# A change to a kernel

A Trainium2 kernel in Tile. Each change is traced through the code before it is run; then its result is given, and at the end why.

## The inputs

From the reference program:

~~~python
D_MODEL = 1024
BATCH = 1
SEQ = 256
DEPTH = 2
PLE_DIM = 256
N_EVEN = (DEPTH + 1) // 2
N_ODD = DEPTH // 2
DA_HEADS = 4
DA_HEAD_DIM = 64
DA_V_DIM = 2 * DA_HEAD_DIM
DA_QK_WIDTH = DA_HEADS * 2 * DA_HEAD_DIM
DA_WIDTH = DA_HEADS * DA_V_DIM
ROPE_THETA = 500000.0
ROT_DIM = DA_HEAD_DIM // 4
Q_BLOCK = 128
SC_WIDTH = 512
SC_WIDTH_CONV = 3
EVEN_IN_WIDTH = 3 * DA_QK_WIDTH // 2 * 2 // 2 * 0 + DA_QK_WIDTH * 2 + DA_WIDTH + 3 * SC_WIDTH
GM_WIDTH = D_MODEL
GM_GROUPS = 8
GM_GROUP_CH = GM_WIDTH // GM_GROUPS
GM_CHUNK = 128
D_FF = 2816
N_EXPERTS = 8
TOP_K = 2
MOE_BLOCK = 256
RMS_EPS = 1e-6
LN_EPS = 1e-5
kernel_name = "hybrid_diffattn_shortconv_gmlp_moe_ple"
_drawn_inputs = setup_inputs
def setup_inputs(seed: int = 0) -> dict:
    key = jax.random.key(seed)
    ks = list(jax.random.split(key, 40))
    cnt = [0]
    def nk():
        cnt[0] += 1
        return ks[cnt[0] - 1]
    def nrm(shape, scale):
        return scale * jax.random.normal(nk(), shape, jnp.float32)
    def gain(shape):
        return 1.0 + nrm(shape, 0.05)
    x = nrm((BATCH, SEQ, D_MODEL), 1.0)
    p = nrm((DEPTH, BATCH, SEQ, PLE_DIM), 1.0)
    positions = (jax.random.randint(nk(), (BATCH, 1), 0, 1024, jnp.int32)
                 + jnp.arange(SEQ, dtype=jnp.int32)[None, :])
    dsc = D_MODEL ** -0.5
    return {
        "x": x,
        "p": p,
        "positions": positions,
        "ln_mix": gain((DEPTH, D_MODEL)),
        "ln_ffn": gain((DEPTH, D_MODEL)),
        "ln_ple": gain((DEPTH, D_MODEL)),
        "a_w_in": nrm((N_EVEN, D_MODEL, EVEN_IN_WIDTH), dsc),
        "a_lambda": nrm((N_EVEN, 4, DA_HEAD_DIM), 0.1),
        "a_subln": gain((N_EVEN, DA_V_DIM)),
        "a_conv_w": nrm((N_EVEN, SC_WIDTH, SC_WIDTH_CONV), SC_WIDTH_CONV ** -0.5),
        "a_w_out": nrm((N_EVEN, DA_WIDTH + SC_WIDTH, D_MODEL), (DA_WIDTH + SC_WIDTH) ** -0.5),
        "ffn_w1": nrm((N_EVEN, D_MODEL, D_FF), dsc),
        "ffn_w3": nrm((N_EVEN, D_MODEL, D_FF), dsc),
        "ffn_w2": nrm((N_EVEN, D_FF, D_MODEL), D_FF ** -0.5),
        "c_w_in": nrm((N_ODD, D_MODEL, 2 * GM_WIDTH), dsc),
        "c_ln_g": gain((N_ODD, GM_WIDTH)),
        "c_ln_b": nrm((N_ODD, GM_WIDTH), 0.02),
        "c_w_s": nrm((N_ODD, GM_GROUPS, GM_CHUNK, GM_CHUNK), GM_CHUNK ** -0.5),
        "c_b_s": 1.0 + nrm((N_ODD, GM_GROUPS, GM_CHUNK), 0.1),
        "c_w_out": nrm((N_ODD, GM_WIDTH, D_MODEL), GM_WIDTH ** -0.5),
        "router_w": nrm((N_ODD, D_MODEL, N_EXPERTS), dsc),
        "moe_w1": nrm((N_ODD, N_EXPERTS, D_MODEL, D_FF), dsc),
        "moe_w3": nrm((N_ODD, N_EXPERTS, D_MODEL, D_FF), dsc),
        "moe_w2": nrm((N_ODD, N_EXPERTS, D_FF, D_MODEL), D_FF ** -0.5),
        "ple_gate": nrm((DEPTH, D_MODEL, D_MODEL), dsc),
        "ple_proj": nrm((DEPTH, PLE_DIM, D_MODEL), PLE_DIM ** -0.5),
        "final_norm": gain((D_MODEL,)),
    }
def setup_inputs(seed=0):
    import zlib
    import numpy as np
    out = dict(_drawn_inputs(seed))
    spreads = {}
    factors = {'ln_ple': 3.459, 'c_ln_b': 4.948, 'c_ln_g': 3.056}
    for name, (base, spread) in spreads.items():
        noise = np.random.default_rng([zlib.crc32(name.encode()), seed]).standard_normal(out[name].shape)
        drawn = base * np.exp(spread * noise) if base else spread * noise
        out[name] = jnp.asarray(drawn.astype(out[name].dtype))
    for name, factor in factors.items():
        out[name] = (out[name] * factor).astype(out[name].dtype)
    return out
~~~

## The kernel

This version passes the check below. Parts that the changes do not touch are left out, as marked.

~~~python
import math
from contextlib import ExitStack
import numpy as np
import concourse.bass as bass
import concourse.tile as tile
from concourse import mybir
from concourse._compat import with_exitstack
F32 = mybir.dt.float32
F32R = mybir.dt.float32r
BF = mybir.dt.bfloat16
I32 = mybir.dt.int32
U32 = mybir.dt.uint32
ET = mybir.EngineType
AF = mybir.ActivationFunctionType
ALU = mybir.AluOpType
AX = mybir.AxisListType
PSUM = bass.MemoryType.PSUM
P = 128
D = 1024
F = 2816
NE = 8
CAP = 128
SLICES = [384] * 6 + [256] * 2
SOFF = [sum(SLICES[:i]) for i in range(len(SLICES))]
NSL = len(SLICES)
RAWC = 3072
CVC = 1536
RAWA, RAWB = 4, 3
CVA, CVB = 4, 1
PARTS = [[(0, 512), (512, 512)], [(1024, 512), (1536, 512)], [(2048, 384), (2432, 384)]]
NPT = len(PARTS)
def first_of(s):
    return PARTS[s][0][0]
def wide(s):
    return sum(w for _, w in PARTS[s])
class Stream:
    def __init__(self, nc, raws, cvs, cols=RAWC, fixed=None):
        self.nc, self.raws, self.cvs, self.cols, self.fixed = nc, raws, cvs, cols, fixed
        self.specs, self.loaded, self.n_load = [], [], 0
        self.chunks, self.ready, self.n_conv = [], [], 0
        self.cur, self.pos, self.n_use = None, 0, 0
        self.spare = {}
        self.base, self.ahead, self.parts, self.stop = 0, len(cvs), 1, None
    def add(self, parts, lens):
        i = len(self.specs)
        self.specs.append(parts)
        off = 0
        for n in lens:
            self.chunks.append((i, off, n))
            off += n
    def rows(self, units, cut=0):
        total = sum(u[3] for u in units)
        room = total % self.cols or self.cols
        i = 0
        while i < len(units):
            j, n = i, 0
            while j < len(units) and n < room:
                n += units[j][3]
                j += 1
            assert n == room
            parts, off, a = [], 0, i
            while a < j:
                b = a + 1
                while b < j and units[b][0] is units[a][0] and units[b][2:] == units[a][2:] \
                        and units[b][1] == units[b - 1][1] + 1:
                    b += 1
                w, k, c0, n1 = units[a]
                src = w[k * P:(k + b - a) * P, c0:c0 + n1].rearrange("(k p) f -> p k f", p=P)
                parts.append((off, n1, b - a, src))
                off += n1 * (b - a)
                a = b
            m, q, u = -(-room // CVC), room // 512, 512
            if cut and j == len(units):
                m = cut
            if room % 512:
                q, u = room // 384, 384
            self.add(parts, [(q // m + (x < q % m)) * u for x in range(m)])
            i, room = j, self.cols
    def slab(self, w, s):
        n = SLICES[s]
        kk = min(8, self.cols // n)
        for k in range(0, 8, kk):
            src = w[k * P:(k + kk) * P, SOFF[s]:SOFF[s] + n].rearrange("(k p) f -> p k f", p=P)
            self.add([(0, n, kk, src)], [4 * n, 4 * n] if kk == 8 else [kk * n])
    def prefetch(self, most=99):
        depth = len(self.fixed[0]) if self.fixed else sum(n for _, n in self.raws)
        while self.n_load < len(self.specs):
            if self.n_load in self.spare:
                self.loaded.append((self.n_load, self.spare[self.n_load]))
                self.n_load += 1
                continue
            if sum(i not in self.spare for i, _ in self.loaded) >= min(depth, most):
                return
            if self.fixed:
                t = self.fixed[0][self.n_load % depth]
            else:
                q = (self.n_load - self.base - sum(self.base <= i < self.n_load for i in self.spare)) % depth
                pool = self.raws[0][0] if q < self.raws[0][1] else self.raws[1][0]
                t = pool.tile([P, RAWC], F32, tag="raw", name="raw")
            for off, w, m, src in self.specs[self.n_load]:
                self.nc.sync.dma_start(t[:, off:off + w * m].rearrange("p (k f) -> p k f", k=m), src)
            self.loaded.append((self.n_load, [(0, t)]))
            self.n_load += 1
    def set_aside(self, ti, tiles):
        (off, w, m, src), = self.specs[ti]
        assert off == 0 and m == len(tiles)
        for i, t in enumerate(tiles):
            self.nc.sync.dma_start(t, src[:, i])
        self.spare[ti] = [(i * w, t) for i, t in enumerate(tiles)]
    def convert(self):
        while self.n_conv < min(self.stop or len(self.chunks), self.n_use + self.ahead):
# ... lines 112 to 114 left out
            base, raw = [u for u in raw if u[0] <= off][-1]
            if self.fixed:
                hi, lo = self.fixed[1]
            else:
                cp = self.cvs[self.n_conv % len(self.cvs)]
                hi = cp.tile([P, CVC], F32R, tag="whi", name="whi")
                lo = cp.tile([P, CVC], F32R, tag="wlo", name="wlo")
            m = self.parts if n % (256 * self.parts) == 0 else 1
            for i in range(m):
                a, b = n * i // m, n * (i + 1) // m
# ... lines 125 to 127 left out
            self.n_conv += 1
            if self.n_conv == len(self.chunks) or self.chunks[self.n_conv][0] != ti:
                self.loaded.pop(0)
                self.prefetch()
    def take(self, n):
        if self.cur is None or self.pos == self.cur[2]:
            self.convert()
            self.cur, self.pos = self.ready.pop(0), 0
            self.n_use += 1
        hi, lo, m = self.cur
        o = self.pos
        self.pos += n
        assert self.pos <= m
        return hi[:, o:o + n], lo[:, o:o + n]
@with_exitstack
def decoder_trunk(ctx: ExitStack, tc: tile.TileContext, x, p, positions, ln_mix, ln_ffn, ln_ple, a_w_in,
                  a_lambda, a_subln, a_conv_w, a_w_out, ffn_w1, ffn_w3, ffn_w2, c_w_in, c_ln_g, c_ln_b,
                  c_w_s, c_b_s, c_w_out, router_w, moe_w1, moe_w3, moe_w2, ple_gate, ple_proj, final_norm,
                  out, stop=None):
    nc = tc.nc
    V, S, T, G = nc.vector, nc.scalar, nc.tensor, nc.gpsimd
    cst = ctx.enter_context(tc.tile_pool(name="cst", bufs=1))
    smp = ctx.enter_context(tc.tile_pool(name="smp", bufs=4))
    ohp = ctx.enter_context(tc.tile_pool(name="ohp", bufs=2))
    sop = ctx.enter_context(tc.tile_pool(name="sop", bufs=1))
    psp = ctx.enter_context(tc.tile_pool(name="psp", bufs=4, space=PSUM))
    rawp = ctx.enter_context(tc.tile_pool(name="rawp", bufs=RAWA))
    cvp = ctx.enter_context(tc.tile_pool(name="cvp", bufs=CVA))
    t4p = ctx.enter_context(tc.tile_pool(name="t4p", bufs=12))
    scope = ExitStack()
    ctx.enter_context(scope)
    cvp2 = scope.enter_context(tc.tile_pool(name="cvp2", bufs=CVB)) if CVB else None
    big = [scope.enter_context(tc.tile_pool(name="t4b", bufs=8))]
    fixed = {}
    def t4(shape=(P, 1024), dt=F32, name="t4"):
        if name in fixed:
            return fixed[name]
        return t4p.tile(list(shape), dt, tag="t4", name=name)
    def tb4(shape=(P, 1024), dt=F32, name="tb4"):
        if big[0] is None:
            return t4(shape, dt, name)
        return big[0].tile(list(shape), dt, tag="tb4", name=name)
    def bank(name="bank", g="B"):
        return psp.tile([P, 512], F32, tag="bank" + g, name=name)
    def sm(n=1, dt=F32, name="s"):
        return smp.tile([P, n], dt, tag=f"s{n}{dt}", name=name)
    def bcast(src, n, off=0):
        return bass.AP(tensor=src.tensor, offset=src.offset + off, ap=[[0, P], [1, n]])
    h = cst.tile([P, 2, D], F32, name="h")
    xs = x[0].rearrange("(t p) d -> p t d", p=P)
    def gain(src, i, eng=nc.gpsimd):
        t = t4(name="gain")
        eng.dma_start(t, bcast(src, D, i * D))
        return t
    g_row = t4(name="grow")
    nc.sync.dma_start(g_row[0:1], ln_mix[0:1])
    for sl in (slice(0, 512), slice(512, 1024)):
        nc.sync.dma_start(h[:, 0, sl], xs[:, 0, sl])
    st = Stream(nc, [(rawp, RAWA)], [cvp] * CVA + [cvp2] * CVB)
    wi = a_w_in[0]
    CQK, CV, CB, CC, CH = 0, 1024, 1536, 2048, 2560
    st.rows([(wi, 0, CQK, 1024)])
    st.rows([(wi, k, CQK, 1024) for k in range(1, 8)] + [(wi, k, c, 512) for c in (CV, CC, CH, CB) for k in range(8)])
    wo = a_w_out[0]
    st.rows([(wo, k, 0, 1024) for k in (4, 5, 6, 7, 0, 1, 2, 3)])
    pp0, pg0, ci, co = ple_proj[0], ple_gate[0], c_w_in[0], c_w_out[0]
    pp1, pg1 = ple_proj[1], ple_gate[1]
    st.rows([(pp0, k, 0, 1024) for k in range(2)])
    for s in range(NSL):
        st.slab(ffn_w1[0], s)
        st.slab(ffn_w3[0], s)
    w2f = ffn_w2[0]
    st.rows([(w2f, k, 0, 1024) for k in range(22)])
    st.rows([(pg0, k, 0, 1024) for k in range(8)])
    for c in (1024, 0):
        st.rows([(ci, k, c, 1024) for k in range(8)])
    st.rows([(co, k, 0, 1024) for k in range(8)])
    steps = [(e, s) for e in range(NE) for s in range(NPT)]
    m1 = [moe_w1[0, e] for e in range(NE)]
    m3 = [moe_w3[0, e] for e in range(NE)]
    m2 = [moe_w2[0, e] for e in range(NE)]
    beside = []
    def up_rows(e, s):
        return [(w, k, first_of(s), wide(s)) for w in (m1[e], m3[e]) for k in range(8)]
    def down_rows(e, s, n=D):
        return [(m2[e], first_of(s) // P + j, c, n) for c in range(0, D, n) for j in range(wide(s) // P)]
    def add_steps():
        st.rows(up_rows(0, 0))
        for e in range(NE):
            st.rows(up_rows(e, 1) + down_rows(e, 0), 0 if e else 3)
            if not e:
                beside.append(len(st.specs) - 1)
            st.rows(up_rows(e, 2))
            if e < NE - 1:
                st.rows(down_rows(e, 1) + up_rows(e + 1, 0))
                st.rows(down_rows(e, 2))
            else:
                st.rows(down_rows(e, 1))
                st.rows(down_rows(e, 2, 512))
    def add_again(stream, e):
        def one(w, k, c, n):
            stream.add([(0, n, 1, w[k * P:(k + 1) * P, c:c + n].rearrange("(k p) f -> p k f", p=P))], [n])
        for s in range(NPT + 1):
            if s < NPT:
                for w in (m1[e], m3[e]):
                    for k in range(8):
                        for c, n in PARTS[s]:
                            one(w, k, c, n)
            if s:
                for j in range(wide(s - 1) // P):
                    for c in (0, 512):
                        one(m2[e], first_of(s - 1) // P + j, c, 512)
    moe_tile, moe_chunk = len(st.specs), len(st.chunks)
    add_steps()
    st.parts = 2
    st.rows([(pp1, k, 0, 1024) for k in range(2)])
    st.rows([(pg1, k, 0, 1024) for k in range(8)])
    st.prefetch(1)
    nc.sync.dma_start(h[:, 1], xs[:, 1])
    st.prefetch(2)
    pos_i = cst.tile([P, 2], I32, name="pos_i")
    nc.sync.dma_start(pos_i, positions.rearrange("o (t p) -> p (o t)", p=P))
    lam_in = cst.tile([P, 256], F32, name="lam_in")
    nc.sync.dma_start(lam_in, bcast(a_lambda, 256))
    subl = cst.tile([P, 1], F32, name="subl")
    nc.sync.dma_start(subl, a_subln.rearrange("o p -> p o"))
    cw = cst.tile([P, 4, 3], F32, name="cw")
    nc.sync.dma_start(cw, a_conv_w[0].rearrange("(j p) w -> p j w", p=P))
    rw = cst.tile([P, 8, NE], F32, name="rw")
    nc.sync.dma_start(rw, router_w[0].rearrange("(k p) e -> p k e", p=P))
    st.prefetch()
    jp = t4((P, P), name="jp")
    G.iota(jp, pattern=[[1, P]], base=0, channel_multiplier=-1, allow_small_or_imprecise_dtypes=True)
    iota = cst.tile([P, P], F32, name="iota")
    G.iota(iota, pattern=[[1, P]], base=0, channel_multiplier=0, allow_small_or_imprecise_dtypes=True)
    ident = cst.tile([P, P], F32, name="ident")
    V.tensor_scalar(ident, jp, 0.0, None, op0=ALU.is_equal)
    before = cst.tile([P, P], BF, name="before")
    V.tensor_scalar(before, jp, 0.0, None, op0=ALU.is_gt)
    identb = cst.tile([P, P], BF, name="identb")
    V.tensor_scalar(identb, jp, 0.0, None, op0=ALU.is_equal)
    maskb = cst.tile([P, P], BF, name="maskb")
    V.tensor_scalar(maskb, jp, 0.0, -1e30, op0=ALU.is_gt, op1=ALU.mult)
    onesf = t4((1, P), name="onesf")
    V.memset(onesf, 1.0)
    rbc = cst.tile([P, 256], F32, name="rbc")
    ones = cst.tile([P, P], BF, name="ones")
    V.memset(ones, 1.0)
    mhalf = cst.tile([P, 4], F32, name="mhalf")
    V.memset(mhalf, -0.5)
    euler = cst.tile([P, 1], F32, name="euler")
    V.memset(euler, math.e)
    def rstd_of(ms, eps, m=1, more=()):
        v = sm(m, name="var")
        G.tensor_scalar(v, ms, eps, None, op0=ALU.add)
        for part in more:
            G.tensor_add(v, v, part)
        r = smp.tile([P, m], F32, tag=f"r{m}", name="rstd")
        G.tensor_tensor(r, v, mhalf[:, :m], op=ALU.pow)
        return r
    def halves():
        return [slice(0, 512), slice(512, 1024)]
    class Tr:
        def __init__(self, name, nb=8, small=0):
            nt = (nb + 3) // 4
            al = [tb4] * (nt - small) + [t4] * small
            self.h = [f((P, 4, 256), F32R, name + "h") for f in al]
            self.l = [f((P, 4, 256), F32R, name + "l") for f in al]
        def hi(self, k, tb=None):
            a = self.h[k // 4][:, k % 4]
            return a if tb is None else a[:, tb * P:(tb + 1) * P]
        def lo(self, k, tb=None):
            a = self.l[k // 4][:, k % 4]
            return a if tb is None else a[:, tb * P:(tb + 1) * P]
    hot = [False]
    def urgent(f):
        def run(*a, **k):
            if not hot[0]:
                return f(*a, **k)
            with tc.high_priority(150):
                return f(*a, **k)
        return run
    @urgent
    def mean_sq(tb, dst):
        ms = sm(2, name="ms")
        for i, sl in enumerate(halves()):
            S.activation(dst[:, sl], h[:, tb, sl], AF.Square, scale=D ** -0.5, accum_out=ms[:, i:i + 1])
        return rstd_of(ms[:, 0:1], 1e-6, 1, [ms[:, 1:2]])
    @urgent
    def gained(tb, g, dst):
        for i, sl in enumerate(halves()):
            V.tensor_mul(dst[:, sl], h[:, tb, sl], g[i] if isinstance(g, list) else g[:, sl])
    def rstds():
        junk = t4(name="sq")
        return [mean_sq(tb, junk) for tb in range(2)]
    def across(r):
        b = bank("rb")
        for tb in range(2):
            T.transpose(b[:, tb * P:(tb + 1) * P], r[tb].to_broadcast([P, P]), ident)
        S.activation(rbc, b[:, :256], AF.Copy)
    def on2(o, a, n=2):
        V.tensor_mul(o, a.rearrange("p (a c) -> p a c", c=256), rbc[:, None, :].to_broadcast([P, n, 256]))
    @urgent
    def transpose_split(tr, src, tb, nblk=8):
        for q in range(nblk // 4):
            b = bank("tp")
            for j in range(4):
                c = (q * 4 + j) * P
                T.transpose(b[:, j * P:(j + 1) * P], src[:, c:c + P], ident)
            bv = b.rearrange("p (a c) -> p a c", a=4)
            hi = tr.h[q][:, :, tb * P:(tb + 1) * P]
            S.activation(hi, bv, AF.Copy)
            V.tensor_sub(tr.l[q][:, :, tb * P:(tb + 1) * P], bv, hi.bitcast(F32))
    def norm_T(g, name, mid=None):
        tr, extra = Tr(name), None
        for tb in range(2):
            hg = t4(name="hg")
            gained(tb, g, hg)
            transpose_split(tr, hg, tb)
            if tb == 0 and mid:
                extra = mid()
        r = rstds()
        return (tr, r, extra) if mid else (tr, r)
    def mm3(o, ah, al, bh, bl, first, last, **kw):
        T.matmul(o, ah, bh, start=first, stop=False, **kw)
        T.matmul(o, ah, bl, start=False, stop=False, **kw)
        T.matmul(o, al, bh, start=False, stop=last, **kw)
    def lin_tok(tr, ks, banks, first=0, last=0, done=None, cuts=(((0, 512), (512, 512)),) * 2):
        todo = [(i, k, hf) for i, k in enumerate(ks) for hf in range(2)]
        n, npc = len(ks), 2 * len(ks)
        groups = ([todo[:first]] if first else []) + [[t] for t in todo[first:npc - last]] \
            + ([todo[npc - last:]] if last else [])
        for gi, grp in enumerate(groups):
            ws = [st.take(512) for _ in grp]
            end = gi == len(groups) - 1
            for tb in range(2):
                for ci, (c0, w) in enumerate(cuts[tb]):
                    o, b = slice(c0 % 512, c0 % 512 + w), banks[tb][ci][:, :w]
                    for (i, k, f), (wh, wl) in zip(grp, ws):
                        if f == c0 // 512:
                            mm3(b, tr.hi(k, tb), tr.lo(k, tb), wh[:, o], wl[:, o], i == 0, i == n - 1)
                    if end and done:
                        done(tb, slice(c0, c0 + w), b)
    def feat_piece(tr, k, wh, wl, nb, banks, col0, first, last):
        for j in range(nb):
            c = col0 + j * 256
            o = banks[c // 512][:, c % 512:c % 512 + 256]
            a, b = wh[:, j * P:(j + 1) * P], wl[:, j * P:(j + 1) * P]
            kw = dict(skip_group_check=True)
            T.matmul(o, a, tr.hi(k), start=first and c % 512 == 0, stop=False, **kw)
            T.matmul(o, a, tr.lo(k), start=False, stop=False, **kw)
            T.matmul(o, b, tr.hi(k), start=False, stop=last, **kw)
    def residual(r=None):
        @urgent
        def done(tb, sl, b):
            hs = h[:, tb, sl]
            if r is None:
                V.tensor_add(hs, b, hs)
            else:
                V.scalar_tensor_tensor(hs, b, r[tb], hs, op0=ALU.mult, op1=ALU.add)
        return done
    def load_p(i):
        pt = t4((P, 2, 256), name="pin")
        nc.gpsimd.dma_start(pt, p[i, 0].rearrange("(t p) d -> p t d", p=P))
        return pt
    def ple_t(pt):
        pT = t4((P, 2, 2, 256), F32R, "pT")
        b = bank("pT")
        for tb in range(2):
            for j in range(2):
                T.transpose(b[:, j * 256 + tb * P:j * 256 + (tb + 1) * P], pt[:, tb, j * P:(j + 1) * P], ident)
        bv = b.rearrange("p (a c) -> p a c", a=2)
        S.activation(pT[:, 0], bv, AF.Copy)
        V.tensor_sub(pT[:, 1], bv, pT[:, 0].bitcast(F32))
        return pT
    def ple_p(pT, grp="B"):
        pps = [t4(name="pps") for _ in range(2)]
        ws = [[st.take(512) for _ in range(2)] for _ in range(2)]
        for tb in range(2):
            ts = slice(tb * P, (tb + 1) * P)
            for hf in range(2):
                b = bank("pp", grp)
                for k in range(2):
                    mm3(b, pT[:, 0, k, ts], pT[:, 1, k, ts], *ws[k][hf], k == 0, k == 1)
                S.activation(pps[tb][:, hf * 512:(hf + 1) * 512], b, AF.Copy)
        return pps
    def finish():
        for tb in range(2):
            nc.sync.dma_start(out[0].rearrange("(t p) d -> p t d", p=P)[:, tb], h[:, tb])
    gb = [bank("gb") for _ in range(2)]
    for b, sl in zip(gb, halves()):
        T.matmul(b, onesf, g_row[0:1, sl], start=True, stop=True)
    hT, r_mix0 = norm_T(gb, "hT")
    across(r_mix0)
    r8 = cst.tile([P, 2], F32, name="r8")
# ... lines 423 to 434 left out
    posf = cst.tile([P, 2], F32, name="posf")
    V.tensor_copy(posf, pos_i)
    ang = cst.tile([P, 2, 8], F32, name="ang")
# ... lines 438 to 440 left out
    kk = cst.tile([P, 2, 8], F32, name="kk")
    MAGIC = 12582912.0
# ... lines 443 to 450 left out
    sin = cst.tile([P, 2, 8], F32, name="sin")
    cos = cst.tile([P, 2, 8], F32, name="cos")
# ... lines 453 to 456 left out
    lam = cst.tile([P, 1], F32, name="lam")
    ls = cst.tile([P, 2], F32, name="ls")
# ... lines 459 to 465 left out
    nlam = cst.tile([P, 1], F32, name="nlam")
# ... lines 467 to 493 left out
    sums = [cst.tile([P, 2, 4], F32, name=f"sums{i}") for i in range(2)]
    def attn_unit(qb, hd):
        n = (qb + 1) * P
        sc = [bank("sc") for _ in range(2)]
        for c in range(2):
            T.matmul(sc[c][:, qb * P:n], identb, maskb, start=True, stop=False, skip_group_check=True)
            T.matmul(sc[c][:, :n], qT[c * 64:(c + 1) * 64, hd, qb * P:(qb + 1) * P],
                     kT[c * 64:(c + 1) * 64, hd, :n], start=False, stop=True, skip_group_check=True)
        nm = sm(2, name="nm")
        su = sums[qb][:, :, hd:hd + 1]
        e = t4((P, 3, 256), name="e")
        for c in range(2):
            V.tensor_reduce(nm[:, c:c + 1], sc[c][:, :n], axis=AX.X, op=ALU.max, negate=True)
        for c in range(2):
            S.activation(e[:, c, :n], sc[c][:, :n], AF.Exp, bias=nm[:, c:c + 1], accum_out=su[:, c])
        lr = sm(2, name="lr")
        V.reciprocal(lr[:, 0:1], su[:, 1])
# ... lines 511 to 516 left out
    def attn_pv(qb):
        o = bank("pv")
        for hd in range(4):
            for kb in range(qb + 1):
                T.matmul(o[:, hd * P:(hd + 1) * P], wT[qb][:, hd, kb * P:(kb + 1) * P],
                         vv[:, kb, hd * P:(hd + 1) * P], start=hd == 0 and kb == 0, stop=kb == qb,
                         skip_group_check=True)
        r0 = sm(4, name="r0")
# ... lines 525 to 545 left out
    def attn():
        yield from attn_pre()
        for qb in range(2):
            for hd in range(4):
                attn_unit(qb, hd)
                yield
        for qb in range(2):
            attn_pv(qb)
            yield
    ag = attn()
    def hook():
        next(ag, None)
# ... lines 558 to 566 left out
    def feat512(evac):
        bks = [bank("fp", "A") for _ in range(2)]
        for k in range(8):
            wh, wl = st.take(512)
            feat_piece(hT, k, wh, wl, 4, bks, 0, k == 0, k == 7)
            if k % 2:
                hook()
        for i in range(2):
            evac(i, bks[i])
    def half(t, i):
        return t[:, 2 * i:2 * i + 2].rearrange("p a c -> p (a c)")
    cg = t4((P, 4, 256), name="cg")
    cv = t4((P, 4, 256), name="cv")
    def c_in(i, b):
        on2(cg[:, 2 * i:2 * i + 2], b)
    def conv_in(i, b):
        V.tensor_mul(half(cg, i), b, half(cg, i))
        on2(cg[:, 2 * i:2 * i + 2], half(cg, i))
        for j in (2 * i, 2 * i + 1):
            V.tensor_scalar(cv[:, j], cg[:, j], cw[:, j, 2:3], None, op0=ALU.mult)
            V.scalar_tensor_tensor(cv[:, j, 1:], cg[:, j, :255], cw[:, j, 1:2], cv[:, j, 1:],
                                   op0=ALU.mult, op1=ALU.add)
            V.scalar_tensor_tensor(cv[:, j, 2:], cg[:, j, :254], cw[:, j, 0:1], cv[:, j, 2:],
                                   op0=ALU.mult, op1=ALU.add)
        on2(cv[:, 2 * i:2 * i + 2], half(cv, i))
    def conv_out(i, b):
        V.tensor_mul(half(cv, i), b, half(cv, i))
        S.activation(half(cat.h[1], i), half(cv, i), AF.Copy)
        V.tensor_sub(half(cat.l[1], i), half(cv, i), half(cat.h[1], i).bitcast(F32))
# ... lines 596 to 598 left out
    for _ in ag:
# ... lines 600 to 606 left out
    def ple(g, pps, pT=None, gf=None):
        if pT is not None:
            hT, r, pps = norm_T(g, "hT", lambda: ple_p(pT))
        else:
            hT, r = norm_T(g, "hT")
        bk = [[bank("pg", "A") for _ in range(2)] for _ in range(2)]
        gts = [t4(name="gate") for _ in range(2)]
        parts, fs = [[], []], [None, None]
        @urgent
        def done(tb, sl, b):
            gt = gts[tb][:, sl]
            S.activation(gt, b, AF.Sigmoid, scale=r[tb])
            V.tensor_mul(gt, gt, pps[tb][:, sl])
            V.tensor_add(h[:, tb, sl], h[:, tb, sl], gt)
            if gf is None:
                return
            ms = sm(1, name="ms")
            S.activation(pps[tb][:, sl], h[:, tb, sl], AF.Square, scale=D ** -0.5, accum_out=ms)
            parts[tb].append(ms)
            (G if sl.stop - sl.start == 512 else V).tensor_mul(gt, h[:, tb, sl], gf[:, sl])
            if sl.stop < D:
                return
            fs[tb] = rstd_of(parts[tb][0], 1e-6, 1, parts[tb][1:])
            for hs in halves():
                o = gts[tb][:, hs]
                if tb:
                    V.tensor_scalar(o, o, fs[tb], None, op0=ALU.mult)
                else:
                    S.activation(o, o, AF.Copy, scale=fs[tb])
                nc.sync.dma_start(out[0].rearrange("(t p) d -> p t d", p=P)[:, tb, hs], o)
        cuts = [((0, 512), (512, 512))] * 2
        if gf is not None:
            cuts[1] = ((0, 512), (512, 256), (768, 256))
            bk[1].append(bank("pg"))
        lin_tok(hT, range(8), bk, 4, 6 if gf is None else 8, done, cuts)
    hT, r_ffn0, pps = norm_T(g_ffn0, "hT", lambda: ple_p(pT0))
    across(r_ffn0)
    gT = Tr("gT", 22, 4)
    for s in range(NSL):
        nb = SLICES[s] // P
        ab = [bank("ap", "A") for _ in range(2)]
        b3 = [bank("b3p") for _ in range(2)] if nb == 3 else [bank("b3p")]
        if nb == 2:
            ab = ab[:1]
        for bks in (ab, b3):
            for k in range(8):
                wh, wl = st.take(SLICES[s])
                feat_piece(hT, k, wh, wl, nb, bks, 0, k == 0, k == 7)
        gt = t4((P, 4, 256), name="sil")
        for i in range(len(ab)):
            n = min(2, nb - 2 * i)
            f0 = SOFF[s] // P + 2 * i
            sl = gt[:, 2 * i:2 * i + n].rearrange("p a c -> p (a c)")
            on2(gt[:, 2 * i:2 * i + n], ab[i][:, :n * 256], n)
            S.activation(sl, sl, AF.Silu)
            V.tensor_mul(sl, b3[i][:, :n * 256], sl)
            for j in range(n):
                S.activation(gT.hi(f0 + j), gt[:, 2 * i + j], AF.Copy)
                V.tensor_sub(gT.lo(f0 + j), gt[:, 2 * i + j], gT.hi(f0 + j).bitcast(F32))
    g_ple0 = gain(ln_ple, 0)
    bk = [[bank("f2", "A") for _ in range(2)] for _ in range(2)]
# ... lines 668 to 712 left out
    lin_tok(hT, range(8), bk, 4, 6, vdone)
    ub = [bank("up") for _ in range(4)]
    for k in range(8):
        for hf in range(2):
# ... lines 717 to 724 left out
    for i in range(4):
        b = bank("sgp")
        for j in range(2):
            gi = 2 * i + j
            for tb in range(2):
                T.matmul(b[:, j * 256 + tb * P:j * 256 + (tb + 1) * P], vn[tb][0][:, gi * P:(gi + 1) * P],
                         wsT[:, gi], start=j == 0 and tb == 0, stop=True, skip_group_check=True)
        tmp = t4((P, 2, 2, P), name="sgt")
        V.tensor_add(tmp, b.rearrange("p (a t c) -> p a t c", a=2, t=2),
# ... lines 734 to 740 left out
    st.stop = moe_chunk
# ... lines 742 to 747 left out
    rawp2 = ctx.enter_context(tc.tile_pool(name="rawp2", bufs=RAWB, reuse_waits="tile"))
    gp = ctx.enter_context(tc.tile_pool(name="gp", bufs=1, reuse_waits="tile"))
    st.raws, st.cvs, st.base, st.parts = [(rawp, RAWA), (rawp2, RAWB)], [cvp] * CVA, moe_tile, 1
    assert st.n_conv == moe_chunk
    st.prefetch()
    st.stop, st.ahead = None, CVA - 1
    st.convert()
    st.ahead = CVA
# ... lines 756 to 763 left out
    def square(tb, i):
        sl = halves()[i]
        S.activation(hT[tb].rearrange("p a c -> p (a c)")[:, sl], h[:, tb, sl], AF.Square, scale=D ** -0.5,
                     accum_out=sums[tb][:, i:i + 1])
# ... lines 768 to 782 left out
    def split_hi(tb, i):
        S.activation(hnh[tb][:, halves()[i]], hg[tb][:, halves()[i]], AF.Copy, scale=r_ffn1[tb])
    def split_hn(tb, i):
        sl, r = halves()[i], r_ffn1[tb]
        if tb == 0:
            split_hi(tb, i)
        V.scalar_tensor_tensor(hnl[tb][:, sl], hg[tb][:, sl], r, hnh[tb][:, sl].bitcast(F32), op0=ALU.mult,
                               op1=ALU.subtract)
# ... lines 791 to 806 left out
    m8 = cst.tile([P, 2, NE], F32, name="m8")
    i8 = cst.tile([P, 2, NE], U32, name="i8")
# ... lines 809 to 813 left out
    oh = cst.tile([P, 2, 2, NE], F32, name="oh")
    V.tensor_tensor(oh, iota[:, None, None, :NE].to_broadcast([P, 2, 2, NE]),
                    i2[:, :, :, None].to_broadcast([P, 2, 2, NE]), op=ALU.is_equal)
    A = cst.tile([P, 2, NE], BF, name="A")
    V.tensor_add(A, oh[:, :, 0], oh[:, :, 1])
    pen = cst.tile([P, 2, NE], F32, name="pen")
    V.tensor_scalar(pen, A, -1e4, 1e4, op0=ALU.mult, op1=ALU.add)
    b = bank("rk")
    T.matmul(b[:, 0:NE], before, A[:, 0], start=True, stop=True, skip_group_check=True)
    T.matmul(b[:, NE:2 * NE], before, A[:, 1], start=False, stop=False, skip_group_check=True)
    T.matmul(b[:, NE:2 * NE], ones, A[:, 0], start=False, stop=True, skip_group_check=True)
    T.matmul(b[:, 2 * NE:3 * NE], ones, A[:, 0], start=False, stop=False, skip_group_check=True)
    T.matmul(b[:, 2 * NE:3 * NE], ones, A[:, 1], start=False, stop=True, skip_group_check=True)
    rank = cst.tile([P, 2, NE], F32, name="rank")
    V.tensor_add(rank.rearrange("p t e -> p (t e)"), b[:, 0:2 * NE], pen.rearrange("p t e -> p (t e)"))
    cnt = cst.tile([P, NE + 1], F32, name="cnt")
    cnt_i = cst.tile([P, NE + 1], I32, name="cnt_i")
    rank2 = cst.tile([P, 2, NE], F32, name="rank2")
    Gt = cst.tile([P, 2, NE], F32, name="Gt")
    def counts():
        V.tensor_copy(cnt[:, :NE], b[:, 2 * NE:3 * NE])
        V.reduce_max(cnt[:, NE:NE + 1], cnt[:, :NE], axis=AX.X)
        V.tensor_copy(cnt_i, cnt)
        V.tensor_scalar(rank2, rank, -float(CAP), None, op0=ALU.add)
        g01 = sm(4, name="g01").rearrange("p (t j) -> p t j", t=2)
        for tb in range(2):
            df = sm(name="df")
            V.tensor_scalar(df, m8[:, tb, 1:2], m8[:, tb, 0:1], r_ffn1[tb], op0=ALU.subtract, op1=ALU.mult)
            G.tensor_tensor(g01[:, tb, 1:2], euler, df, op=ALU.pow)
        V.tensor_scalar(g01[:, :, 0:1], g01[:, :, 1:2], 1.0, None, op0=ALU.add)
        V.reciprocal(g01[:, :, 0:1], g01[:, :, 0:1])
        V.tensor_mul(g01[:, :, 1:2], g01[:, :, 1:2], g01[:, :, 0:1])
        V.tensor_mul(oh, oh, g01[:, :, :, None].to_broadcast([P, 2, 2, NE]))
        V.tensor_add(Gt, oh[:, :, 0], oh[:, :, 1])
    def prep(es, rk, ctxs):
        ne = len(es)
        so = fixed["so"] if "so" in fixed else sop.tile([P, 2, 2, P], F32R, tag="so", name="so")
        for tb in range(2):
            for i in range(2):
                V.tensor_scalar(so[:, tb, i], iota, rk[:, tb, es[i % ne]:es[i % ne] + 1], None, op0=ALU.is_equal)
        xg = [[t4((P, 8, P), F32R, f"xg{i}{a}") for a in range(2)] for i in range(ne)]
        for i in range(ne):
            ctxs[es[i]] = dict(x=[[xg[i][a][:, k] for k in range(8)] for a in range(2)], y=None)
        def gather(q, a):
            src, b = (hnh, hnl)[a], bank("xgp")
            for j in range(2):
                k = q * 2 + j
                for tb in range(2):
                    T.matmul(b[:, j * 256:(j + 1) * 256], src[tb][:, k * P:(k + 1) * P],
                             so[:, tb].rearrange("p a c -> p (a c)"), start=j == 0 and tb == 0,
                             stop=tb == 1, skip_group_check=True)
            bv = b.rearrange("p (j i c) -> p i j c", j=2, i=2)
            for i in range(ne):
                S.activation(xg[i][a][:, 2 * q:2 * q + 2], bv[:, i], AF.Copy)
        def gates(i):
            b = bank("gp")
            for tb in range(2):
                T.transpose(b[:, tb * P:(tb + 1) * P], so[:, tb, i].bitcast(F32), ident)
            for tb in range(2):
                T.matmul(b[:, 256:257], so[:, tb, i].bitcast(F32), Gt[:, tb, es[i]:es[i] + 1], start=False,
                         stop=tb == 1, skip_group_check=True)
            gs = fixed["gs"] if "gs" in fixed else ohp.tile([P, 256], F32R, tag="gs", name="gs")
            S.activation(gs, b[:, :256], AF.Copy)
            gg = fixed["gg"] if "gg" in fixed else ohp.tile([P, 1], F32, tag="gg", name="gg")
            V.tensor_copy(gg, b[:, 256:257])
            ctxs[es[i]].update(gs=gs, gg=gg)
        qa = [(q, a) for a in range(2) for q in range(4)] if rk is rank and es[0] == 0 else \
            [(q, a) for q in range(4) for a in range(2)]
        return [lambda q=q, a=a: gather(q, a) for q, a in qa], [lambda i=i: gates(i) for i in range(ne)]
    def mtile(name, shape, dt):
        return fixed[name] if name in fixed else gp.tile(shape, dt, tag=name, name=name)
    def up(c, s, stream):
        r = []
        for nm in ("a", "b"):
            o = [bank(nm, "A") for _ in PARTS[s]]
            for k in range(8):
                for (_, w), ob in zip(PARTS[s], o):
                    wh, wl = stream.take(w)
                    mm3(ob[:, :w], c["x"][0][k], c["x"][1][k], wh, wl, k == 0, k == 7)
            r.append(o)
        g = t4(name="g")
        for (c0, w), oa in zip(PARTS[s], r[0]):
            sl = slice(c0 - first_of(s), c0 - first_of(s) + w)
            S.activation(g[:, sl], oa[:, :w], AF.Silu)
        for (c0, w), ob in zip(PARTS[s], r[1]):
            sl = slice(c0 - first_of(s), c0 - first_of(s) + w)
            V.tensor_mul(g[:, sl], ob[:, :w], g[:, sl])
        return g
    def turn(g, s):
        t = mtile("gTe", [P, 2, 1024], F32R)
        for (c0, w) in PARTS[s]:
            c0 -= first_of(s)
            b = bank("gTp")
            for j in range(w // P):
                T.transpose(b[:, j * P:(j + 1) * P], g[:, c0 + j * P:c0 + (j + 1) * P], ident)
            S.activation(t[:, 0, c0:c0 + w], b[:, :w], AF.Copy)
            V.tensor_sub(t[:, 1, c0:c0 + w], b[:, :w], t[:, 0, c0:c0 + w].bitcast(F32))
        return t
    def down(c, s, t, stream, jobs=(), done=None):
        if c["y"] is None:
            c["y"] = [bank("y") for _ in range(2)]
        nb, jobs = wide(s) // P, list(jobs)
        todo = [(j, hf) for hf in range(2) for j in range(nb)] if done else [(j, hf) for j in range(nb) for hf in range(2)]
        for j, hf in todo:
            wh, wl = stream.take(512)
            mm3(c["y"][hf], t[:, 0, j * P:(j + 1) * P], t[:, 1, j * P:(j + 1) * P], wh, wl,
                s == 0 and j == 0, s == NPT - 1 and j == nb - 1)
            if done and j == nb - 1:
                done(hf)
            if jobs and hf:
                jobs.pop(0)()
        for f in jobs:
            f()
    def yevac(c, hf):
        t = c["yt", hf] = t4((P, 2, 512), F32R, "y")
        S.activation(t[:, 0], c["y"][hf], AF.Copy, scale=c["gg"])
        V.scalar_tensor_tensor(t[:, 1], c["y"][hf], c["gg"], t[:, 0].bitcast(F32), op0=ALU.mult, op1=ALU.subtract)
    def combine(c, hf):
        t, sl = c["yt", hf], halves()[hf]
        bs = [bank("cb") for _ in range(2)]
        for tb, b in enumerate(bs):
            for i in range(2):
                T.matmul(b, c["gs"][:, tb * P:(tb + 1) * P], t[:, i], start=i == 0, stop=i == 1)
        for tb, b in enumerate(bs):
            V.tensor_add(h[:, tb, sl], b, h[:, tb, sl])
    def first(steps, rk):
        e0, last = steps[0][0], steps[-1][0]
        ctxs = {}
        gather, gates = prep(list(range(e0, min(e0 + 1, last) + 1)), rk, ctxs)
        if rk is rank:
            split_hn(1, 0)
            split_hn(1, 1)
            counts()
            st.convert()
            order.__exit__(None, None, None)
        for f in gather:
            f()
        for f in gates:
            f()
        return ctxs
    def experts(steps, rk, stream, ctxs, jobs):
        e0, last = steps[0][0], steps[-1][0]
        prev, done = None, None
        for e, s in steps:
            end = (e, s) == steps[-1]
            g = up(ctxs[e], s, stream)
            if done is not None:
                for hf in range(2):
                    combine(done, hf)
                done = None
            work = jobs.pop((e, s), [])
            if s == NPT - 1 and e != last and (e - e0) % 2:
                gather, gates = prep((e + 1, e + 2)[:last - e], rk, ctxs)
                work = gather + work
                for i, f in enumerate(gates):
                    jobs.setdefault((e + 1 + i, 1), []).append(f)
            if prev is not None:
                pe, ps, pt = prev
                down(ctxs[pe], ps, pt, stream, work)
                if ps == NPT - 1:
                    done = ctxs.pop(pe)
                    for hf in range(2):
                        yevac(done, hf)
            t = (urgent(turn) if end and not stream.fixed else turn)(g, s)
            prev = (e, s, t)
        pe, ps, pt = prev
        if stream.fixed:
            down(ctxs[pe], ps, pt, stream)
            for hf in range(2):
                yevac(ctxs[pe], hf)
                combine(ctxs[pe], hf)
            return
        down(ctxs[pe], ps, pt, stream, (), urgent(lambda hf: yevac(ctxs[pe], hf)))
        for hf in range(2):
            urgent(combine)(ctxs[pe], hf)
    ctxs = first(steps, rank)
    st.set_aside(beside[0], [t4(name="spare") for _ in range(3)])
    tail = {}
    def tail_loads():
        tail["p"] = load_p(1)
        tail["g"] = gain(ln_ple, 1)
    def tail_gf():
        tail["gf"] = gain(final_norm, 0)
    def tail_p():
        tail["pT"] = ple_t(tail["p"])
    experts(steps, rank, st, ctxs, {(NE - 1, 0): [tail_loads], (NE - 1, 1): [tail_p, tail_gf]})
    if stop == "moe":
        return finish()
    ple(tail["g"], None, tail["pT"], tail["gf"])
_INS = ['x', 'p', 'positions', 'ln_mix', 'ln_ffn', 'ln_ple', 'a_w_in', 'a_lambda', 'a_subln', 'a_conv_w',
        'a_w_out', 'ffn_w1', 'ffn_w3', 'ffn_w2', 'c_w_in', 'c_ln_g', 'c_ln_b', 'c_w_s', 'c_b_s', 'c_w_out',
        'router_w', 'moe_w1', 'moe_w3', 'moe_w2', 'ple_gate', 'ple_proj', 'final_norm']
_OUTS = [((1, 256, 1024), 'float32')]
def kernel(**inputs):
    import concourse.bacc as _bacc
    from concourse.bass_utils import run_bass_kernel_spmd as _run
    nc = _bacc.Bacc("TRN2", target_bir_lowering=False, num_devices=1)
    arrays, args = {}, []
    for name in _INS:
        a = np.ascontiguousarray(inputs[name])
        arrays[f"in_{name}_dram"] = a
        args.append(nc.dram_tensor(f"in_{name}_dram", a.shape, mybir.dt.from_np(a.dtype),
                                   kind="ExternalInput").ap())
    for i, (shape, dtype) in enumerate(_OUTS):
        args.append(nc.dram_tensor(f"out_{i}_dram", shape, mybir.dt.from_np(np.dtype(dtype)),
                                   kind="ExternalOutput").ap())
    with tile.TileContext(nc) as tc:
        decoder_trunk(tc, *args)
    r = _run(nc, [arrays], core_ids=[0])
    return r.results[0]["out_0_dram"]
~~~

## The check

Each version is built for the chip and then run in the instruction-level simulator with its race detector on. The run must end, and the outputs must be finite and agree with the reference within bounds. A version can fail by a data race, a semaphore race, a deadlock, NaN or inf, wrong values, a read of memory that it has not written, or a refusal by the build. The simulator fills memory that was never written with NaN and refuses most reads of bytes that still belong to an earlier tile. Tile gives a tile its slot at its first write; tiles of one tag take their slots in the order in which the code first writes them, while other ready work may be reordered; a deadlock over slots is found when the kernel is built. The race detector takes semaphore waits and drains, with what follows from them, as order. Queue order serves between TensorE's matmuls and transposes, except in the row-tile case below; on another engine it does not order a compute instruction's write after an earlier compute instruction's read, whatever the distance. It also counts as data races, when nothing orders them, two engines on one PSUM bank and 32-partition quadrant, reads included; two matmuls from different row tiles of one tiling mode into one bank and quadrant; and two Pool instructions in which different Q7 cores both read or both write the same 16 partitions, the cores being counted from each operand's start partition. A wait on an engine's compute instruction covers its earlier compute instructions. Most reads of SBUF or PSUM bytes last written under another tensor's name are refused, padding included.

## Change 1, to the kernel above

~~~diff
--- before.py
+++ after.py
@@ -988,7 +988,11 @@
             urgent(combine)(ctxs[pe], hf)
     ctxs = first(steps, rank)
     st.set_aside(beside[0], [t4(name="spare") for _ in range(3)])
-    tail = {}
+    tail, again = {}, {}
+    def again_tiles():
+        again.update({f"xg0{a}": t4((P, 8, P), F32R) for a in range(2)})
+        again.update(y=t4((P, 2, 512), F32R, "y2"), cvo=t4((P, 2, 512), F32R, "cvo"), raw2=t4((P, 512), name="raw2"),
+                     g=t4(name="g2"), so=sop.tile([P, 2, 2, P], F32R, tag="so", name="so2"))
     def tail_loads():
         tail["p"] = load_p(1)
         tail["g"] = gain(ln_ple, 1)
@@ -996,7 +1000,22 @@
         tail["gf"] = gain(final_norm, 0)
     def tail_p():
         tail["pT"] = ple_t(tail["p"])
-    experts(steps, rank, st, ctxs, {(NE - 1, 0): [tail_loads], (NE - 1, 1): [tail_p, tail_gf]})
+    experts(steps, rank, st, ctxs, {(NE - 1, 2): [again_tiles, tail_loads, tail_p, tail_gf]})
+    cmax = nc.values_load(cnt_i[0:1, NE:NE + 1], min_val=0, max_val=256)
+    again.update(gTe=mtile("gTe", [P, 2, 1024], F32R), gs=ohp.tile([P, 256], F32R, tag="gs", name="gs2"),
+                 gg=ohp.tile([P, 1], F32, tag="gg", name="gg2"))
+    fixed.update(again)
+    raws, cvf = [again["raw2"]], (again["cvo"][:, 0], again["cvo"][:, 1])
+    with tc.If(cmax > CAP):
+        for e in range(NE):
+            ce = nc.values_load(cnt_i[0:1, e:e + 1], min_val=0, max_val=256)
+            with tc.If(ce > CAP):
+                st2 = Stream(nc, [], [None], 512, (raws, cvf))
+                es = [(e, s) for s in range(NPT)]
+                add_again(st2, e)
+                st2.prefetch()
+                experts(es, rank2, st2, first(es, rank2), {})
+    fixed.clear()
     if stop == "moe":
         return finish()
     ple(tail["g"], None, tail["pT"], tail["gf"])
~~~

### Trace

1. The diff, in order.
   - `again_tiles` makes six `t4` tiles: `xg00`, `xg01`, `y`, `cvo`, `raw2` and `g`. It also makes one `so` tile from `sop`.
   - The jobs move from `(NE - 1, 0)` and `(NE - 1, 1)` to `(NE - 1, 2)`, with `again_tiles` first.
   - `cnt_i[0:1, NE:NE + 1]` is loaded into a register. New tiles for `gTe` (`gp`, one slot), `gs` and `gg` (`ohp`, two slots) are made, and `fixed` is filled.
   - `tc.If(cmax > CAP)` holds eight inner `tc.If(ce > CAP)` blocks. Each one streams an expert again with `rank2` and `Stream(..., 512, (raws, cvf))`.
   - `fixed.clear()` comes before the last `ple`.

2. Do the jobs run? At `(7, 2)` the previous step is `(7, 1)`, so `down(ctxs[7], 1, pt, stream, work)` gets four jobs. `wide(1) // P` is 8, and one job is popped at each `hf == 1`, so all four run. `tail_p` follows `tail_loads`, so `tail["p"]` exists. Before `ple`, `tail["g"]`, `tail["pT"]` and `tail["gf"]` are set.

3. Are the counts written? `V.tensor_copy(cnt_i, cnt)` in `counts()` covers all nine columns, and `cnt[:, NE:NE + 1]` comes from `reduce_max`. `first(steps, rank)` calls `counts()` long before the loads. The values are at most 256, which matches `max_val=256`.

4. Do the shapes in the branch hold? With `es = [e]`, `ne` is 1, and both `so[:, tb, i]` get expert e's one-hot through `es[i % ne]`. Only `xg[0]` is made, under the names `xg00` and `xg01`, and both are in `fixed`. `gates` reads `so[:, tb, 0]`, which was written. `Gt` and `rank2` come from `counts()`. `rank2 = rank - 128` selects ranks 128 to 255, and the 1e4 penalty stays out of range. This closes.

5. Does the small stream line up with its consumers?
   - `add_again` adds one chunk of `n` per piece: for s=0, 8 × 2 pieces of 512 for each of two weights. `up` takes them in the same k-then-part order. For s=2 both pieces are 384 wide, and `up` takes `w` = 384.
   - In the loop, `up(s)` comes before `down(s-1)`, as `add_again` has it. The last `down` takes 3 × 2 × ... = `wide(2) // P` × 2 = 12 pieces, and 12 are added.
   - `down` gets no `done` argument in the fixed branch, so j is the outer loop on both sides.

6. Does the single `y` tile clash between halves? For a fixed stream the code runs `yevac(ctxs[pe], hf)` and then `combine(ctxs[pe], hf)` for each half. Half 1's write is thus a tracked write after half 0's matmul reads, and Tile orders it. `cvo[:, 0]` and `cvo[:, 1]` are 512 columns each and no chunk is wider. Part of `convert` is left out; the printed `hi, lo = self.fixed[1]` fits.

7. Single-slot tags: the last earlier `so` reader is `gates` for expert 7, run at `(7, 1)`. The new `so` is first written inside the branch. The old `gTe` is last read by the final `down(7, 2)`, before the new one's first write. `ohp` has two slots, and expert 7's `gs` plus the new one fit. These tags do not block.

8. Do the `t4` slots suffice? `t4p` has `bufs=12`, each 4096 bytes, and every `t4` tile shares tag `t4`. First the tiles that must survive into and past the branch:
   - `tail["g"]`, `tail["pT"]` and `tail["gf"]` are first written before the If, and the last `ple` reads them after it. That is 3 slots. `pin` ends with `ple_t`.
   - `gather` in the branch reads `hnh[0]`, `hnh[1]`, `hnl[0]` and `hnl[1]`, each 1024 fp32-sized columns, 4 KiB.

9. Which pool holds `hnh` and `hnl`? Their allocation is in left-out lines, so the printed space has to speak. Per-partition bytes:
   - `t4p` 49152, `rawp` 4 × 12288 = 49152, `cvp` 4 × 12288 = 49152.
   - `rawp2` 3 × 12288 = 36864, `gTe` 8192.
   - `sop` 2048, `ohp` about 2112.
   - `cst` about 13000: `h` 8192, `rbc` and `lam_in` 1024 each, `iota` and `ident` 512 each, four BF squares 1024, and small ones.
   - That is about 209700, with `smp` on top.

   The Trainium skill's SBUF page gives about 208 KiB usable, 212992 bytes. Four more tiles of 4096 make about 226000, so they fit in neither `cst` nor `gp`. The swap from `cvp2` plus `t4b` (12288 + 32768 = 45056) to `rawp2` plus `gTe` (36864 + 8192 = 45056) is exact, so nothing else sits there. `tb4` falls back to `t4` once `big[0]` is None. The `t4` pool is the place left.

10. That reading is tested against the passing code. After `first(steps, rank)`, `xg` holds 4 slots, `spare` 3 and `hnh`/`hnl` 4. `g` of the current step holds 1, since it is released by `turn` before the next `g` is written. The sum is 12, exactly `bufs`, which fits a code that sets aside just three tiles.

11. The branch by hand. The order of first writes is `raw2` (`st2.prefetch()`), `xg00` and `xg01` (`gather`), `cvo` (`convert`), `g` (`up`), `y` (`yevac`). All six are shared by all eight inner blocks through `fixed`, so none is released before the last expert's code. `hnh` and `hnl` are read again by expert 7's `gather`. At the first `yevac` of e=0, the slots held are 3 tail + 4 `hn` + `raw2`, `xg00`, `xg01`, `cvo`, `g` = 12. `y` needs a thirteenth.

12. Can any of the twelve be freed first? The tail tiles wait for `ple`, after the If. The `hn` tiles, `raw2`, `xg`, `cvo` and `g` wait for the blocks of experts 1 to 7, which come after this write in the code. The earlier `y` tiles, `g` and `pin` of the normal pass are already excluded. The runtime value of `cmax` does not matter, as the slots are planned for the code of both outcomes. The write of `y` waits for releases that follow it.

13. Remaining places: PSUM tags `bankB` and `bankA` rotate four slots each as in the normal pass. In the branch `y` holds two B banks, `turn` one more and `combine` two after `yevac`. No bank shortage shows.

14. Weighing: names, shapes, stream order and ranks close. The thirteenth live tile of tag `t4` would be met at build on every schedule, whatever the data. It leans on an unseen allocation that the byte sum places in `t4p`. The forecast is a slot deadlock found by the build.

Verdict before the run: it deadlocks (chance of passing: 30 in 100).

### Result

The version deadlocked.

~~~text
DeadlockException: Deadlock detected!
Tile whi_18540 (needed by I-18542, InstActivation from kernel.py::125) is waiting for a slot of tag 'whi' (without tag= or offset=, a tile's tag is its name) of pool 'cvp' (bufs=4); all of that tag's slots are held by whi_10434, whi_10450, whi_10463, whi_18536.
Tile raw2_10329 (needed by I-10512, BassTileConditionalBlock from kernel.py::1009) is waiting for a slot of tag 't4' of pool 't4p' (bufs=12); only 7 of that tag's slots are held (by gain_10344, gain_10374, hnh_4112, hnh_4113, hnl_4114, hnl_4115, pT_10356), but this control-flow block can't start until as many are free as its body uses.
If the tiles on a line above must be live at the same time, raise bufs= for their tag or give some of them another tag.
  line 1039, in kernel: with tile.TileContext(nc) as tc:
~~~

## Trying a fix

Step 11 found it. Its seven survivors are the message's `gain_10344`, `gain_10374`, `pT_10356`, two `hnh` and two `hnl`, leaving 5 of 12 `t4` slots for a body using 6. The block needs them free at entry, so `raw2_10329` is named; `whi_18540` likely queues behind it.

~~~diff
--- before.py
+++ after.py
@@ -1001,5 +1001,5 @@
     def tail_p():
         tail["pT"] = ple_t(tail["p"])
-    experts(steps, rank, st, ctxs, {(NE - 1, 2): [again_tiles, tail_loads, tail_p, tail_gf]})
+    experts(steps, rank, st, ctxs, {(NE - 1, 2): [again_tiles, tail_loads, tail_p]})
     cmax = nc.values_load(cnt_i[0:1, NE:NE + 1], min_val=0, max_val=256)
     again.update(gTe=mtile("gTe", [P, 2, 1024], F32R), gs=ohp.tile([P, 256], F32R, tag="gs", name="gs2"),
@@ -1019,4 +1019,5 @@
     if stop == "moe":
         return finish()
+    tail_gf()
     ple(tail["g"], None, tail["pT"], tail["gf"])
 _INS = ['x', 'p', 'positions', 'ln_mix', 'ln_ffn', 'ln_ple', 'a_w_in', 'a_lambda', 'a_subln', 'a_conv_w',
~~~

With `final_norm` loaded after the block, six `t4` tiles survive into it and six slots remain for `raw2`, `xg00`, `xg01`, `cvo`, `g` and `y`. First writes keep code order, so the late gain cannot take a slot early. `ple` still receives the same three tiles and no space is added. The fit has no slot to spare, and the branch's conversions and semaphores were never simulated, so a hidden second fault remains the main risk. Chance of passing: 80 in 100.

The patched version passed the check.

The run confirms that the patched version builds and passes with the `final_norm` gain first written after the block, though it was not run on a chip. The result does not show whether the inputs entered `cmax > CAP`, so the branch's values and waits may remain unexercised. The patch cures the fault for the check. It gives up the chance to load that gain beside expert 7; the other moved jobs and the branch remain.

## Why change 1 failed

The deciding rule is the message's own: a control-flow block "can't start until as many are free as its body uses". Tile gives a slot at first write, so making the tiles in `again_tiles` reserved nothing, while the body's need counts all at once at its start. Before the change no block stood between the expert loop and `ple`, so `t4` tiles rotated one write at a time.

On a chip. The build stops while the instructions are being ordered, so no program exists and nothing reaches a chip.

The trace in hindsight. The forecast was right. Steps 8 to 11 decided it: 3 tail + 4 `hnh`/`hnl` + 6 = 13 against `bufs=12`.

Step 12 is false in "The write of `y` waits for releases that follow it": by the message the block as a whole waits, at `raw2`, with 7 slots held. Step 11's "slots held are 3 tail + 4 `hn` + `raw2`, `xg00`, `xg01`, `cvo`, `g` = 12" describes a state never reached, though its total of tiles is right.

Step 9 placed `hnh` and `hnl` in `t4p` from a byte sum, because their allocation is left out. The message confirms it. Step 6 leaned on the partly left-out `convert`; the patched version passed without an edit there, but the result does not show that the branch ran.

To carry over. When tiles are first written inside a Tile conditional block while others of their tag are held across it for later code, add one slot for each of these new tiles to the slots held across it, tag by tag, and compare the sum with `bufs`. The block needs the slots of these new tiles all free before it starts.
